# A change to a kernel

A Trainium2 kernel in Tile. Each change is traced through the code before it is run; then its result is given, and at the end why.

## The inputs

From the reference program:

~~~python
D_MODEL = 1024
BATCH = 1
SEQ = 1024
DEPTH = 2
N_MIXERS = 2
N_A_LAYERS = (DEPTH + 1) // 2
N_B_LAYERS = DEPTH // 2
NORM_EPS = 1e-5
D_FF = 4 * D_MODEL
N_MOD = 6
S5_WIDTH = D_MODEL
S5_GROUP = 16
S5_GROUPS = S5_WIDTH // S5_GROUP
S5_STATE = 64
S5_CHUNK = 128
S5_DT_MIN = 0.001
S5_DT_MAX = 0.1
M2_D_INNER = 2 * D_MODEL
M2_HEADDIM = 64
M2_HEADS = M2_D_INNER // M2_HEADDIM
M2_GROUPS = 4
M2_HPG = M2_HEADS // M2_GROUPS
M2_STATE = 128
M2_CONV = 4
M2_CHUNK = 128
M2_CONV_DIM = M2_D_INNER + 2 * M2_GROUPS * M2_STATE
M2_IN_DIM = M2_D_INNER + M2_CONV_DIM + M2_HEADS
M2_DT_MIN = 0.001
M2_DT_MAX = 0.1
kernel_name = 'hybrid_s5_ssd_adaln_trunk'
~~~

The reference program's inputs, by name, type and shape:

~~~text
x: float32 [1, 1024, 1024]
c: float32 [1, 1024]
ada_w: float32 [2, 1024, 6144]
ada_b: float32 [2, 6144]
norm_mix_g: float32 [2, 1024]
norm_mlp_g: float32 [2, 1024]
mlp_w1: float32 [2, 1024, 4096]
mlp_w2: float32 [2, 4096, 1024]
s5_w_in: float32 [1, 1024, 1024]
s5_lambda_re: float32 [1, 64, 64]
s5_lambda_im: float32 [1, 64, 64]
s5_log_dt: float32 [1, 64]
s5_b_re: float32 [1, 64, 64, 16]
s5_b_im: float32 [1, 64, 64, 16]
s5_c_re: float32 [1, 64, 16, 64]
s5_c_im: float32 [1, 64, 16, 64]
s5_d: float32 [1, 1024]
s5_w_glu: float32 [1, 1024, 2048]
s5_b_glu: float32 [1, 2048]
m2_w_in: float32 [1, 1024, 5152]
m2_conv_w: float32 [1, 4, 3072]
m2_conv_b: float32 [1, 3072]
m2_dt_bias: float32 [1, 32]
m2_a_log: float32 [1, 32]
m2_d: float32 [1, 32]
m2_norm_g: float32 [1, 2048]
m2_w_out: float32 [1, 2048, 1024]
final_norm_g: float32 [1024]
~~~

## The kernel

This version passes the check below. Parts that the changes do not touch are left out, as marked.

~~~python
import math
import struct
from contextlib import ExitStack
from types import SimpleNamespace
import concourse.bass as bass
import concourse.tile as tile
from concourse import mybir
from concourse.masks import make_identity
from concourse._compat import with_exitstack
F32 = mybir.dt.float32
F32R = mybir.dt.float32r
I32 = mybir.dt.int32
AF = mybir.ActivationFunctionType
ALU = mybir.AluOpType
PSUM = bass.MemoryType.PSUM
DRAM = bass.MemoryType.DRAM
P = 128
D = 1024
L = 1024
HT = 512
KT = D // P
EARLY = 5
DOWN = "b11", "t3", "t2", "b22", "t1", "t4", "b21"
UPS = 14
EPS = 1e-5
MAGIC = 12582912.0
TWO_PI = 6.283185
C_ADAB = 0
C_GMIX = 96
C_GMLP = 112
C_GFIN = 128
C_BGLU = 136
C_CONVW = 152
C_CONVB = 248
C_D = 272
C_NG = 288
C_N = 304
def bits(v):
    return struct.unpack("I", struct.pack("f", v))[0]
def unbits(v):
    return struct.unpack("f", struct.pack("I", v))[0]
def half_of(half):
    return slice(half * HT, half * HT + HT)
def blk(i, n=P):
    return slice(i * n, i * n + n)
def psum(K):
    K.turn += 1
    i = K.turn % (6 if K.wide else 4)
    if i >= 4:
        return K.pw.tile([P, 512], F32, tag="pw", name="pd")
    return (K.ps if i < 2 or not K.psb else K.psb).tile([P, 512], F32, tag="ps", name="pd")
def psw(K):
    return K.pw.tile([P, 512], F32, tag="pw", name="pm")
def tmp(K, name):
    return K.tmp.tile([P, 512], F32, tag="t", bufs=6, name=name)
def split(K, hi, lo, src):
    K.nc.scalar.copy(hi, src)
    K.nc.vector.tensor_tensor(lo, src, hi.bitcast(F32), op=ALU.subtract)
def unit(K, src, n=1024):
    return unit_of(K, unit_raw(K, src, n), n)
def unit_raw(K, src, n=1024):
    raw = K.raw.tile([P, 1024], F32, tag="raw", name="raw")[:, 0:n]
    K.nc.sync.dma_start(raw, src)
    return raw
def unit_of(K, raw, n=1024):
    K.wturn = (K.wturn + 1) % len(K.wring)
    wt = K.wring[K.wturn]
    hi = wt.tile([P, 1024], F32R, tag="whi", name="whi")[:, 0:n]
    lo = wt.tile([P, 1024], F32R, tag="wlo", name="wlo")[:, 0:n]
    split(K, hi, lo, raw)
    return hi, lo
def unit_ring(K, *pools):
    K.wring, K.wturn = list(pools), -1
def mm3(K, ps, terms, start=True, stop=True, more=False):
    n = len(terms)
    for i, (wh, wl, xh, xl) in enumerate(terms):
        K.nc.tensor.matmul(ps, wh, xh, start=start and i == 0, stop=False, skip_group_check=more)
        K.nc.tensor.matmul(ps, wh, xl, start=False, stop=False, skip_group_check=more)
        K.nc.tensor.matmul(ps, wl, xh, start=False, stop=stop and i == n - 1, skip_group_check=more)
def project(K, u, h, half, p=None, ks=range(KT)):
    p = p or psum(K)
    wh, wl = u
    terms = [(wh[:, blk(k)], wl[:, blk(k)], *h[k][half]) for k in ks]
    mm3(K, p, terms, ks[0] == 0, ks[-1] == KT - 1)
    return p
def rsqrt(K, y, v):
    V = K.nc.vector
    n = v.shape[1]
    i = K.tmp.tile([P, n], I32, tag="rsi", name="rsi")
    t = K.tmp.tile([P, n], F32, tag="rst", name="rst")
    V.tensor_scalar(i, v.bitcast(I32), 1, None, op0=ALU.logical_shift_right)
# ... lines 92 to 95 left out
        V.tensor_tensor(t, t, v, op=ALU.mult)
        V.scalar_tensor_tensor(y, t, 1.5, yy, op0=ALU.add, op1=ALU.mult)
        yy = y
def pss(K):
    return K.pss.tile([P, 512], F32, tag="pss", name="pn")
def spread(K, y, bank=pss):
    pb = bank(K)
    for j in range(4):
        K.nc.tensor.matmul(pb[:, blk(j)], y[:, j:j + 1].to_broadcast([P, P]), K.ident, start=True, stop=True)
    return pb
def rstd_half(K, xs, bank=pss, between=lambda: None):
    nc = K.nc
    ss = tmp(K, "ss")
    for k, xa in enumerate(xs):
        if k == 0:
            nc.scalar.activation(ss, xa, AF.Square)
        else:
            sq = tmp(K, "sq")
            nc.scalar.activation(sq, xa, AF.Square)
# ... lines 115 to 118 left out
    v = K.tmp.tile([P, 4], F32, tag="rsv", name="rsv")
    nc.vector.tensor_scalar(v, pt[:, 0:4], 1.0 / D, EPS, op0=ALU.mult, op1=ALU.add)
    y = K.tmp.tile([P, 4], F32, tag="rsy", name="rsy")
    rsqrt(K, y, v)
    between()
    return spread(K, y, bank)
def rstd_first(K, x, load):
    nc = K.nc
# ... lines 127 to 134 left out
    v = K.tmp.tile([P, 8], F32, tag="rfv", name="rfv")
    nc.vector.tensor_scalar(v, pt[:, 0:8], 1.0 / D, EPS, op0=ALU.mult, op1=ALU.add)
    y = K.tmp.tile([P, 8], F32, tag="rfy", name="rfy")
    rsqrt(K, y, v)
    return [spread(K, y[:, f * 4:f * 4 + 4], psw) for f in range(2)]
def norm_steps(K, x, half, each, bank, order):
    nc = K.nc
    ss = K.br.tile([P, HT], F32, tag="ss", name="ss", bufs=1)
    for n, k in enumerate(order):
        if n == 0:
            nc.scalar.activation(ss, x[k][half], AF.Square)
        else:
            sq = tmp(K, "sq")
            nc.scalar.activation(sq, x[k][half], AF.Square)
            nc.vector.tensor_tensor(ss, ss, sq, op=ALU.add)
        yield
    yield
    pt = bank(K)
    for j in range(4):
        nc.tensor.matmul(pt[:, j:j + 1], ss[:, blk(j)], K.ones, start=True, stop=True)
    v = K.tmp.tile([P, 4], F32, tag="rsv", name="rsv")
    nc.vector.tensor_scalar(v, pt[:, 0:4], 1.0 / D, EPS, op0=ALU.mult, op1=ALU.add)
    y = K.tmp.tile([P, 4], F32, tag="rsy", name="rsy")
    rsqrt(K, y, v)
    for _ in range(4):
        yield
    pb = spread(K, y, bank)
    yield
    for k in order:
        each(k, pb)
        yield
def norm_tile(K, x, h, pb, G, sh):
    t = tmp(K, "nt")
    K.nc.vector.scalar_tensor_tensor(t, x, G, pb, op0=ALU.mult, op1=ALU.mult)
    shift_split(K, t, h, sh)
def shift_split(K, t, h, sh):
    hi, lo = h
    K.nc.scalar.activation(hi, t, AF.Identity, bias=sh)
    K.nc.vector.scalar_tensor_tensor(lo, t, sh, hi.bitcast(F32), op0=ALU.add, op1=ALU.subtract)
def h_tile(K, k, half, s, dtype=F32R):
    nm = f"h{k}{half}{'hl'[s]}"
    return K.hp.tile([P, HT], dtype, tag=nm, name=nm)
def h_half(K, h, half):
    for k in range(KT):
        h[k][half] = (h_tile(K, k, half, 0), h_tile(K, k, half, 1))
def h_new():
    return [[None, None] for _ in range(KT)]
def x_tiles(pool, order=range(KT)):
    x = h_new()
    for k in order:
        for f in range(2):
            x[k][f] = pool.tile([P, HT], F32, tag=f"x{k}{f}", name=f"x{k}{f}")
    return x
def x_load(K, x, src, ks=range(KT)):
    for k in ks:
        for f in range(2):
            K.nc.sync.dma_start(x[k][f], src[k, :, half_of(f)])
def together(main, other, ratio):
    for _ in main:
        for _ in range(ratio):
            next(other, None)
def drain(gen):
    for _ in gen:
        pass
def mod_rows(K, pool, c):
    nc = K.nc
    t = K.raw.tile([P, 1024], F32, tag="raw", name="craw")
    nc.sync.dma_start(t, c.to_broadcast([P, D]))
    K.cond = pool.tile([P, D], F32, name="cond")
    nc.scalar.activation(K.cond, t, AF.Tanh, scale=0.5)
    nc.vector.scalar_tensor_tensor(K.cond, K.cond, 1.0, t, op0=ALU.add, op1=ALU.mult)
def mod_setup(K):
    nc = K.nc
    cc, tc = K.tmp.tile([P, 8], F32, tag="cc", name="cc"), K.tmp.tile([P, 8], F32, tag="ct", name="ct")
    nc.sync.dma_start(cc, K.io.ccol)
    nc.scalar.activation(tc, cc, AF.Tanh, scale=0.5)
    K.condc = K.const.tile([P, 8], F32, name="condc")
    nc.vector.scalar_tensor_tensor(K.condc, tc, 1.0, cc, op0=ALU.add, op1=ALU.mult)
    K.mod = K.const.tile([P, 96], F32, name="mod")
    K.G = K.const.tile([P, 32], F32, name="G")
def mod_block(K, ada, i, j):
    nc = K.nc
    o = i * 48 + j * 8
    acc = K.tmp.tile([P, 8], F32, tag="macc", name="macc")
# ... lines 219 to 226 left out
    if j in (1, 4):
        s = i * 2 + (j == 4)
        g0 = (C_GMLP if j == 4 else C_GMIX) + i * 8
        nc.vector.scalar_tensor_tensor(
            K.G[:, s * 8:s * 8 + 8], m, 1.0, K.cst[:, g0:g0 + 8], op0=ALU.add, op1=ALU.mult
        )
    yield
def mod_dot(K, w, acc):
    pool, bufs = (K.adap, K.nada) if K.adap else (K.raw, 4)
    r = pool.tile([P, 1024], F32, tag="ada" if K.adap else "raw", name="ada", bufs=bufs)
    K.nc.sync.dma_start(r, w)
    K.nc.vector.scalar_tensor_tensor(r, r, 1.0, K.cond, op0=ALU.mult, op1=ALU.mult, accum_out=acc)
def columns(K, rows, n):
    nc = K.nc
    row = K.wt.tile([P, 1024], F32, tag="whi", name="row")
    for f, r in enumerate(rows):
        nc.scalar.copy(row[0:1, half_of(f)], r[0:1])
    pt = pss(K)
    for j in range(n):
        nc.tensor.matmul(pt[:, j:j + 1], row[0:1, blk(j)], K.ones[0:1], start=True, stop=True)
    return pt
def mod_shift(K, w):
    nc = K.nc
    rows = [psum(K), psum(K)]
    for k in range(KT):
        r = K.adap.tile([P, 1024], F32, tag="ada", name="ada", bufs=K.nada)
        nc.sync.dma_start(r, w[k])
        for f in range(2):
            nc.tensor.matmul(
                rows[f][0:1], K.condc[:, k:k + 1], r[:, half_of(f)], start=k == 0, stop=k == KT - 1
            )
        yield
    pt = columns(K, rows, 8)
    nc.vector.scalar_tensor_tensor(
        K.mod[:, 0:8], pt[:, 0:8], 0.5, K.cst[:, C_ADAB:C_ADAB + 8], op0=ALU.mult, op1=ALU.add
    )
def mod_gate(K, ada, k):
    V = K.nc.vector
    acc = K.tmp.tile([P, 1], F32, tag="mac1", name="mac1")
    mod_dot(K, ada[0, 16 + k], acc)
    m = K.mod[:, 16 + k:17 + k]
    V.scalar_tensor_tensor(m, acc, 0.5, K.cst[:, C_ADAB + 16 + k:C_ADAB + 17 + k], op0=ALU.mult, op1=ALU.add)
    V.tensor_scalar(K.g1h[:, k:k + 1], m, 0.5, None, op0=ALU.mult)
def mods(K, ada, i, js):
    for j in js:
        yield from mod_block(K, ada, i, j)
def modv(K, i, j):
    return K.mod[:, i * 48 + j * 8:i * 48 + j * 8 + 8]
def up_save(K, x, half, save):
    for k in range(KT):
        K.nc.gpsimd.dma_start(save[k, :, half_of(half)], x[k][half])
def up_first(K, x, G, sh, save):
    nc, V = K.nc, K.nc.vector
    h = h_new()
    h_half(K, h, 0)
    up_save(K, x, 0, save)
    pb = rstd_half(K, [x[k][0] for k in range(KT)])
    for k in range(KT):
        t, (hi, lo) = x[k][0], h[k][0]
        V.scalar_tensor_tensor(t, t, G[:, k:k + 1], pb, op0=ALU.mult, op1=ALU.mult)
        nc.scalar.activation(hi, t, AF.Identity, bias=sh[:, k:k + 1])
        V.scalar_tensor_tensor(lo, t, sh[:, k:k + 1], hi.bitcast(F32), op0=ALU.add, op1=ALU.subtract)
    return SimpleNamespace(b11=[h[k][0] for k in range(4)], b21=[h[4 + k][0] for k in range(4)])
def up_second(K, pan, pool, x, G, sh, save):
    nc, V = K.nc, K.nc.vector
    def panel(nm):
        return [
            tuple(pool.tile([P, HT], F32R, tag=f"{nm}{j}{s}", name=f"{nm}{j}{s}") for s in "hl") for j in range(4)
        ]
    pan.b22 = [(h_tile(K, 4 + j, 1, 0), h_tile(K, 4 + j, 1, 1)) for j in range(4)]
    pan.t1 = [(h_tile(K, j, 1, 0), h_tile(K, j, 1, 1)) for j in range(4)]
    pan.t4, pan.t3, pan.t2 = panel("t4"), panel("t3"), panel("t2")
    up_save(K, x, 1, save)
    dsh = K.tmp.tile([P, 4], F32, tag="dsh", name="dsh")
    V.tensor_tensor(dsh, sh[:, 4:8], sh[:, 0:4], op=ALU.subtract)
    pb = rstd_half(K, [x[k][1] for k in range(KT)])
    for _ in range(4):
        yield
    for j in range(4):
        t11, t12, t21, t22 = x[j][0], x[j][1], x[4 + j][0], x[4 + j][1]
        for k in (j, 4 + j):
            V.scalar_tensor_tensor(x[k][1], x[k][1], G[:, k:k + 1], pb, op0=ALU.mult, op1=ALU.mult)
        V.tensor_tensor(t11, t12, t11, op=ALU.subtract)
        t2 = tmp(K, "t2")
        V.scalar_tensor_tensor(t2, t22, sh[:, 4 + j:5 + j], t11, op0=ALU.add, op1=ALU.subtract)
        split(K, *pan.t2[j], t2)
        V.scalar_tensor_tensor(t21, t21, sh[:, 4 + j:5 + j], t2, op0=ALU.add, op1=ALU.subtract)
        yield
    for j in range(4):
        t12, t22 = x[j][1], x[4 + j][1]
        V.scalar_tensor_tensor(t12, t22, dsh[:, j:j + 1], t12, op0=ALU.add, op1=ALU.subtract)
        split(K, *pan.t3[j], t12)
        if j % 2:
            yield
    for j in range(4):
        split(K, *pan.t1[j], x[j][0])
    yield
    for j in range(4):
        split(K, *pan.t4[j], x[4 + j][0])
    yield
    for j in range(4):
        shift_split(K, x[4 + j][1], pan.b22[j], sh[:, 4 + j:5 + j])
    yield
    yield
def of_pair(m):
    i = m // 2 * 4 + m % 2
    return i, i + 2
class Up:
    def __init__(self, K, w1, bscr, sscr, cscr):
        self.K, self.w1, self.bscr, self.sscr, self.cscr = K, w1, bscr, sscr, cscr
    def bank(self, m):
        K = self.K
        return (K.ps if m % 4 < 2 else K.psb).tile([P, 512], F32, tag="ps", name="px")
    def second_bank(self):
        return self.K.pw.tile([P, 512], F32, tag="pw", name="pv")
    def product(self, p, u, o, panel, start):
        w = [a[:, o:o + HT] for a in u]
        mm3(self.K, p, [(w[0][:, blk(j)], w[1][:, blk(j)], *panel[j]) for j in range(4)], start, more=True)
    def held(self, p, name, to=None):
        t = tmp(self.K, name)
        if to is None:
            self.K.nc.scalar.copy(t, p)
        else:
            self.K.nc.vector.tensor_tensor(t, to, p, op=ALU.add)
        return t
    def act(self, t, p=None, on_act=False):
        nc = self.K.nc
        if p is not None:
            nc.vector.tensor_tensor(t, t, p, op=ALU.add)
        if on_act:
            nc.scalar.activation(t, t, AF.Relu)
            nc.scalar.activation(t, t, AF.Square)
        else:
            nc.vector.scalar_tensor_tensor(t, t, 0.0, t, op0=ALU.max, op1=ALU.mult)
        return t
    def put(self, nm, m, t):
        self.K.nc.gpsimd.dma_start(self.bscr[DOWN.index(nm)][m // 2][m % 2], t)
    def minus(self, nm, m, a, b, to=None):
        t = to if to is not None else self.K.to.tile([P, HT], F32, tag="tt", name="tt", bufs=4)
        self.K.nc.vector.tensor_tensor(t, a, b, op=ALU.subtract)
        self.put(nm, m, t)
        return t
    def early(self, m, pan):
        nc = self.K.nc
        u0 = unit(self.K, self.w1[of_pair(m)[0]])
        X, Z = self.bank(m), self.second_bank()
        self.product(X, u0, 0, pan.b11, True)
        s1 = self.held(X, "s1")
        nc.gpsimd.dma_start(self.sscr[m], s1)
        self.product(Z, u0, HT, pan.b21, True)
        nc.gpsimd.dma_start(self.cscr[m], self.act(self.held(Z, "s1z", s1), None, True))
    def rows(self, m, pool, late):
        K, V, g = self.K, self.K.nc.vector, SimpleNamespace()
        r0, r1 = [unit_raw(K, self.w1[i]) for i in of_pair(m)]
        g.u0 = unit_of(K, r0) if late else None
        a22 = pool.tile([P, 1024], F32R, tag="br", name="a22", bufs=2)
        g.a22 = a22[:, 0:HT], a22[:, HT:]
        split(K, *g.a22, r1[:, HT:])
        V.tensor_tensor(r1[:, HT:], r1[:, 0:HT], r1[:, HT:], op=ALU.add)
        V.tensor_tensor(r1[:, 0:HT], r0[:, 0:HT], r1[:, 0:HT], op=ALU.subtract)
        V.tensor_tensor(r0[:, 0:HT], r1[:, HT:], r0[:, 0:HT], op=ALU.subtract)
        V.tensor_tensor(r0[:, HT:], r0[:, HT:], r0[:, 0:HT], op=ALU.subtract)
        g.u1 = unit_of(K, r0)
        g.u2 = unit_of(K, r1)
        return g
    def pair(self, m, g, pan, ahead):
        K = self.K
        X = self.bank(m)
        if g.u0:
            s = None
            self.product(X, g.u0, 0, pan.b11, True)
            b12 = self.held(X, "s1")
            Z = self.second_bank()
            self.product(Z, g.u0, HT, pan.b21, True)
        else:
            s, b12 = tmp(K, "s"), tmp(K, "b12")
            K.nc.sync.dma_start(s, self.sscr[m])
            K.nc.sync.dma_start(b12, self.cscr[m])
        self.product(X, g.u1, 0, pan.t2, not g.u0)
        s2 = self.held(X, "s2", s)
        W = self.second_bank()
        self.product(W, g.u2, 0, pan.t3, True)
        s7 = self.held(W, "s7", s)
        if g.u0:
            self.act(b12, Z)
        ahead()
        self.product(X, g.u2, HT, pan.t1, False)
        b21 = self.act(s7, X, not g.u0)
        self.put("b21", m, b21)
        self.product(W, g.a22, 0, pan.t4, False)
        b22 = self.act(s2, W, not g.u0)
        self.put("b22", m, b22)
        self.minus("t3", m, b22, b12)
        self.product(X, g.u1, HT, pan.b22, False)
        if s is None:
            b11 = tmp(K, "r")
            K.nc.scalar.activation(b11, X, AF.Relu)
            self.act(b11)
        else:
            b11 = self.act(s, X, True)
        self.put("b11", m, b11)
        t1 = self.minus("t1", m, b12, b11, b12)
        t2 = self.minus("t2", m, b22, t1)
        self.minus("t4", m, b21, t2)
def mlp_down(K, pool, x, bscr, w2, gate, xscr, mid, extra):
    nc, V = K.nc, K.nc.vector
    held = [h_tile(K, p % 8, 0, p // 8, F32) for p in range(16)]
    A11, A12, A21, A22 = range(4)
    def block(s, a, i):
        return w2[s, i, :, a * 256:a * 256 + 256].rearrange("i p c -> p i c")
    def raw_w(q, s, after):
        if q == 0:
            for j in range(2):
                if after is not None:
                    nc.scalar.copy(held[2 * s + j][:, 0:1], after)
                d = held[2 * s + j].rearrange("p (i c) -> p i c", i=2)
                nc.sync.dma_start(d, block(s, A11, slice(2 * j, 2 * j + 2)))
            return None
        raws = []
        for a in ((A21,), (A22,), (A12,), (A21, A22), (A22,), (A12,))[q - 1]:
            t = K.raw.tile([P, 1024], F32, tag="raw", name="raw")
            nc.sync.dma_start(t.rearrange("p (i c) -> p i c", i=4), block(s, a, slice(0, 4)))
            raws.append(t)
        return raws
    def raw_b(q, s):
        if q == 0:
            t = K.raw.tile([P, 1024], F32, tag="raw", name="br")
        else:
            t = (K.wz, pool)[s // 2 % 2].tile([P, 1024], F32, tag="br", name="br", bufs=2)
        t = t.rearrange("p (a t) -> p a t", a=2)
        nc.sync.dma_start(t, bscr[q][s].rearrange("a p t -> p a t"))
        return t
    def split_w(q, s, raw):
        wt = K.wring[(K.wturn + 1) % len(K.wring)]
        hd = held[2 * s:2 * s + 2]
        if q == 4:
            V.tensor_tensor(raw[0], raw[0], raw[1], op=ALU.add)
        if q > 2:
            return unit_of(K, raw[0])
        K.wturn = (K.wturn + 1) % len(K.wring)
        hi = wt.tile([P, 1024], F32R, tag="whi", name="whi")
        lo = wt.tile([P, 1024], F32R, tag="wlo", name="wlo")
        for j in range(2):
            c = half_of(j)
            if q == 1:
                V.tensor_tensor(hd[j], hd[j], raw[0][:, c], op=ALU.subtract)
            elif q == 2:
                V.tensor_tensor(hd[j], raw[0][:, c], hd[j], op=ALU.subtract)
            split(K, hi[:, c], lo[:, c], hd[j])
        return hi, lo
    def split_w3(s, raw):
        for j in range(2):
            c = half_of(j)
            V.tensor_tensor(raw[:, c], raw[:, c], held[2 * s + j], op=ALU.subtract)
    def split_b(s, t):
        b = []
        for j in range(2):
            k = (2 * s + j) % 8
            b.append((h_tile(K, k, 1, 0), h_tile(K, k, 1, 1)))
            split(K, *b[j], t[:, j])
        return b
    steps = [(q, s) for q in range(7) for s in range(8)]
    raws, ready = {}, {}
    def load(n, after=None):
        if n < len(steps):
            raws[n] = raw_w(*steps[n], after), raw_b(*steps[n])
    def prepare(n):
        if n < len(steps):
            q, s = steps[n]
            w, b = raws.pop(n)
            if q == 3:
                split_w3(s, w[0])
            ready[n] = split_w(q, s, w), split_b(s, b)
    def evacuate(q, i, p):
        def add(m, f):
            V.scalar_tensor_tensor(x[m][f], p, gate[:, m:m + 1], x[m][f], op0=ALU.mult, op1=ALU.add)
        a, b = 2 * i, 2 * i + 1
        for m, f in (
            ((a, 1),), ((b, 0), (b, 1)), ((b, 1),), ((a, 0),), ((b, 0), (a, 0)), ((b, 1),), ((a, 1),)
        )[q]:
            add(m, f)
    def banks(q):
        if q in (0, 6):
            return [(K.ps if i < 2 else K.psb).tile([P, HT], F32, tag="ps", name="py") for i in range(4)]
        if q in (1, 3, 5):
            return [psw(K) if i < 3 else pss(K) for i in range(4)]
    for n in range(3):
        load(n)
# ... lines 515 to 517 left out
    X = None
    back = [(k, 1) for k in range(0, KT, 2)] + [(k, f) for k in range(1, KT, 2) for f in range(2)]
    back += [(k, 0) for k in range(0, KT, 2)]
    for n, (q, s) in enumerate(steps):
        if q == 6 and s == 4:
            break
        (wh, wl), b = ready.pop(n)
# ... lines 525 to 531 left out
        if s == 0:
            X = X if q == 4 or q == 2 else banks(q)
            if q == 0:
                first = X
            if q in (2, 4):
                X = first
        for j in range(2):
            for i in range(4):
                c = blk(2 * i + j)
                mm3(
                    K, X[i], [(wh[:, c], wl[:, c], *b[j])],
                    q not in (2, 4) and s == 0 and j == 0, s == 7 and j == 1, more=True,
                )
        if s == 7:
            for i in range(4):
                evacuate(q, i, X[i])
        if q == 4 and s == 7:
            norms = mid(0, lambda K: K.ps.tile([P, 512], F32, tag="ps", name="pn"), range(KT))
# ... lines 550 to 552 left out
        if q == 0:
            extra()
        if q not in (4, 5):
            extra()
    drain(norms)
# ... lines 558 to 561 left out
    for i in range(4):
        next(norms)
    last = [ready.pop(n + s) for s in range(4)]
    for i in range(4):
        for s, ((wh, wl), b) in enumerate(last):
            for j in range(2):
                c = blk(2 * i + j)
                mm3(K, X[i], [(wh[:, c], wl[:, c], *b[j])], False, s == 3 and j == 1, more=True)
        evacuate(6, i, X[i])
        next(norms)
    drain(norms)
def accumulate(K, us, a, f, m, x, gate, to=None):
    p = psum(K)
    wh, wl = us[m // 2]
    o = (m % 2) * 4
    mm3(K, p, [(wh[:, blk(o + k)], wl[:, blk(o + k)], *a[f, k]) for k in range(4)])
    o = (to or x)[m][f]
    K.nc.vector.scalar_tensor_tensor(o, p, gate[:, m:m + 1], x[m][f], op0=ALU.mult, op1=ALU.add)
def exp_acc(K, pool, x, n, minus_one=False):
    V = K.nc.vector
    def T(nm, dt=F32):
        return pool.tile([P, n], dt, tag=f"ea_{nm}{n}", bufs=1, name=f"ea_{nm}")
# ... lines 584 to 586 left out
    V.tensor_scalar(k, xc, 1.4426950408889634, MAGIC, op0=ALU.mult, op1=ALU.add)
    V.tensor_scalar(k, k, MAGIC, None, op0=ALU.subtract)
# ... lines 589 to 591 left out
    V.tensor_scalar(p, r, fact[8], fact[7], op0=ALU.mult, op1=ALU.add)
    for i in range(6, 0, -1):
        V.tensor_tensor(p, p, r, op=ALU.mult)
        V.tensor_scalar(p, p, fact[i], None, op0=ALU.add)
    V.tensor_tensor(p, p, r, op=ALU.mult)
    V.tensor_scalar(k, k, 127.0, None, op0=ALU.add)
    V.tensor_copy(ki, k)
    V.tensor_scalar(ki, ki, 23, None, op0=ALU.logical_shift_left)
    s = ki.bitcast(F32)
    V.tensor_tensor(p, p, s, op=ALU.mult)
    V.tensor_tensor(e, p, s, op=ALU.add)
    if not minus_one:
        return e
    m1 = T("m1")
    V.scalar_tensor_tensor(m1, s, -1.0, p, op0=ALU.add, op1=ALU.add)
    return e, m1
def sines(K, out, t, turn, bias, u):
    V = K.nc.vector
    V.tensor_scalar(u, t, turn, MAGIC, op0=ALU.add, op1=ALU.add)
    V.scalar_tensor_tensor(u, u, MAGIC, t, op0=ALU.subtract, op1=ALU.subtract)
    K.nc.scalar.activation(out, u, AF.Sin, bias=bias, scale=-TWO_PI)
def s5_tables(K, keep, pool, Lm):
    nc, V, S = K.nc, K.nc.vector, SimpleNamespace()
    def T(nm, n=64):
        return pool.tile([P, n], F32, name=nm, tag=nm, bufs=1)
    def KT_(nm, n=64):
        return keep.tile([P, n], F32, name=nm, tag=nm, bufs=1)
# ... lines 619 to 624 left out
        V.tensor_scalar(b, t, TWO_PI, None, op0=ALU.mult)
# ... lines 626 to 633 left out
    V.tensor_tensor(a, re, dt, op=ALU.mult)
    V.tensor_tensor(th, im, dt, op=ALU.mult)
# ... lines 636 to 638 left out
    V.tensor_scalar(k, k, MAGIC, None, op0=ALU.subtract)
# ... lines 640 to 646 left out
    mag = pool.tile([P, 64, 9], F32, name="mag", tag="mag", bufs=1)
# ... lines 648 to 653 left out
    it = pool.tile([P, 132], I32, name="iti", tag="iti", bufs=1)
# ... lines 655 to 657 left out
    ph = pool.tile([P, 64, 9], F32, name="ph", tag="ph", bufs=1)
# ... lines 659 to 665 left out
    for nm in "12":
        r = keep.tile([P, 64, 9], F32, name="R" + nm, tag="R" + nm, bufs=1)
        u = pool.tile([P, 64, 9], F32, name="su", tag="su", bufs=1)
        sines(K, r, ph, *o[nm], u)
        V.tensor_tensor(r, r, mag, op=ALU.mult)
        S.R.append(r)
    S.phi, kk = KT_("phi"), T("phik")
    V.tensor_scalar(kk, rt, 8.0, MAGIC, op0=ALU.mult, op1=ALU.add)
    V.tensor_scalar(kk, kk, MAGIC, None, op0=ALU.subtract)
    V.scalar_tensor_tensor(S.phi, rt, 8.0, kk, op0=ALU.mult, op1=ALU.subtract)
    s2, nr, ni = T("s2"), T("nr"), T("ni")
    nc.scalar.activation(s2, rt, AF.Sin, scale=TWO_PI / 2)
    nc.scalar.activation(ni, rt, AF.Sin, scale=TWO_PI)
    V.tensor_tensor(s2, s2, s2, op=ALU.mult)
    V.tensor_tensor(s2, s2, m1, op=ALU.mult)
    V.scalar_tensor_tensor(nr, s2, -2.0, em1, op0=ALU.mult, op1=ALU.add)
    V.tensor_tensor(ni, ni, m1, op=ALU.mult)
    den, t = T("den"), T("dent")
    V.tensor_tensor(den, re, re, op=ALU.mult)
    V.tensor_tensor(t, im, im, op=ALU.mult)
    V.tensor_tensor(den, den, t, op=ALU.add)
    V.reciprocal(den, den)
    S.q = []
    for x1, y1, op in ((nr, ni, ALU.add), (ni, nr, ALU.subtract)):
        q, t2 = KT_(f"q{len(S.q)}"), T(f"qt{len(S.q)}")
        V.tensor_tensor(q, x1, re, op=ALU.mult)
        V.tensor_tensor(t2, y1, im, op=ALU.mult)
        V.tensor_tensor(q, q, t2, op=op)
        V.tensor_tensor(q, q, den, op=ALU.mult)
        S.q.append(q)
    S.d = KT_("s5d")
    nc.sync.dma_start(S.d[0:16], K.io.s5_d)
    return S
def s5_front(K, S, pool, outp, m):
    nc, V, io = K.nc, K.nc.vector, K.io
    def TT(o, a, b, op):
        V.tensor_tensor(o, a, b, op=op)
    def T(shape, tag, bufs=1):
        return pool.tile(shape, F32, name=tag, tag=tag, bufs=bufs)
    BC = T([P, 4, 8, 16], "BC", 2)
# ... lines 706 to 715 left out
    V.tensor_scalar(Cs, Cs, S.sgn, None, op0=ALU.mult)
    def cplx(out, X, Y1, Y2, qs):
        sh = [P, 4, 16, 8]
        t = T(sh, "ct")
        out = out[:, qs]
        TT(out, X[:, 0, qs].unsqueeze(3).to_broadcast(sh), Y1[:, qs].unsqueeze(2).to_broadcast(sh), ALU.mult)
        TT(t, X[:, 1, qs].unsqueeze(3).to_broadcast(sh), Y2[:, qs].unsqueeze(2).to_broadcast(sh), ALU.mult)
        TT(out, out, t, ALU.add)
    R1, R2 = [r[:, gs, :] for r in S.R]
    G = SimpleNamespace()
    G.ET = outp.tile([P, 8, 16, 8], F32, name="ET", tag="ET", bufs=2)
    G.Fa = outp.tile([P, 8, 16, 8], F32, name="Fa", tag="Fa", bufs=3)
# ... lines 728 to 737 left out
    kp = K.raw.tile([P, 1024], F32, tag="raw", name="kp")[0:16].rearrange("p (t g h) -> p t g h", t=8, g=8)
# ... lines 739 to 757 left out
def s5_back(K, S, G, pool, outp, m):
    nc, V = K.nc, K.nc.vector
    def T(shape, tag, bufs=1):
        return pool.tile(shape, F32, name=tag, tag=tag, bufs=bufs)
    def O(shape, tag, bufs=2):
        return outp.tile(shape, F32, name=tag, tag=tag, bufs=bufs)
    M = T([P, 1024], "M")
# ... lines 765 to 782 left out
    V.tensor_scalar(u, t, MAGIC, None, op0=ALU.add)
    V.scalar_tensor_tensor(u, u, MAGIC, t, op0=ALU.subtract, op1=ALU.subtract)
    nc.scalar.activation(t, u, AF.Abs)
    G.co, G.si = [], []
    for qd in range(2):
# ... lines 788 to 790 left out
        nc.scalar.activation(co, t[:, qs], AF.Sin, scale=-TWO_PI, bias=S.quarter)
        G.co.append(co)
        G.si.append(si)
def s5_uproj(K, h, w):
    nc = K.nc
    ahead = unit(K, w[0])
    for m in range(KT):
        u = ahead
        if m < KT - 1:
            ahead = unit(K, w[m + 1])
        us = K.raw.tile([P, 1024], F32, tag="raw", name="us").rearrange("p (s c) -> p s c", s=8)
        for f in range(2):
# ... lines 803 to 808 left out
def s5_main(K, S, G, outp, m):
    nc, V = K.nc, K.nc.vector
    def TT(o, a, b, op):
        V.tensor_tensor(o, a, b, op=op)
    def quad(t):
        return t.rearrange("p (g c) -> p g c", g=4)
    U = outp.tile([P, 8, 128], F32, tag="U", name="U", bufs=2)
    nc.sync.dma_start(U, K.uscr[m].rearrange("(g h) s c -> (h s) g c", h=16))
    for qd in range(2):
# ... lines 818 to 828 left out
        for g in range(4):
# ... lines 830 to 832 left out
            )
        r1, r2 = qa, qb
        TT(r1, qb, G.co[qd], ALU.mult)
        TT(r2, qb, G.si[qd], ALU.mult)
        py = psw(K)
        for g in range(4):
            gg = qd * 4 + g
            o = py[:, blk(g)]
            later = py[:, g * P + 1:g * P + P]
            nc.tensor.matmul(o, G.M[:, gg].rearrange("p h t -> p (h t)"), U[:, gg, :], start=True, stop=False)
            for F, r in ((G.Fa, r1), (G.Fb, r2)):
                nc.tensor.matmul(
                    later, F[:, gg].rearrange("p h t -> p (h t)"), r[:, g, 0:127], start=False, stop=F is G.Fb
                )
        gy = tmp(K, "gy")
# ... lines 848 to 850 left out
def s5_gather(K, g, m):
    nc, V = K.nc, K.nc.vector
    t = K.raw.tile([P, 1024], F32, tag="raw", name="gfm").rearrange("p (t c) -> p t c", t=8)
    nc.sync.dma_start(t, K.gscr[m].rearrange("g h t c -> (g h) t c"))
    for f in range(2):
        g[m][f] = (h_tile(K, m, f, 0), h_tile(K, m, f, 1))
        hi, lo = [a.rearrange("p (c t) -> p t c", t=8) for a in g[m][f]]
        src = t[:, :, blk(f, 64)]
        nc.scalar.copy(hi, src)
        V.tensor_tensor(lo, src, hi.bitcast(F32), op=ALU.subtract)
def glu_units(K, w, m):
    return [unit(K, w[i]) for i in (m, 8 + m)]
def glu(K, x, src, g, w, us, begun, ada, mid):
    nc, V = K.nc, K.nc.vector
    bg = K.cst[:, C_BGLU:C_BGLU + 16]
    for mg in range(4):
        for i in range(2):
            mod_gate(K, ada, 2 * mg + i)
            x_load(K, x, src, [2 * mg + i])
        for f, i in sorted(((f, i) for i in range(2) for f in range(2)), key=lambda t: t[mg < 3]):
            m = 2 * mg + i
            pv, pg = begun[f] if m == 0 else (None, None)
            ks = range(EARLY if m == 0 else 0, KT)
            pv = project(K, us[2 * i], g, f, pv, ks)
            pg = project(K, us[2 * i + 1], g, f, pg, ks)
# ... lines 876 to 879 left out
            V.tensor_tensor(x[m][f], x[m][f], y, op=ALU.add)
            if mg == 3 and i == 1:
                mid(f)
        if mg == 2:
# ... lines 884 to 887 left out
def ssd_setup(K, keep, pool, h):
    nc, V, S, io = K.nc, K.nc.vector, SimpleNamespace(), K.io
    def TT(o, a, b, op):
        V.tensor_tensor(o, a, b, op=op)
    def T(nm, sh=(P, 256), dt=F32):
        return pool.tile(list(sh), dt, name=nm, tag=nm, bufs=1)
    def KP(nm, sh=(P, 256)):
        return keep.tile(list(sh), F32, name=nm, tag=nm, bufs=1)
# ... lines 896 to 923 left out
    V.tensor_scalar(z, e, 2.0, None, op0=ALU.add)
# ... lines 925 to 933 left out
    V.scalar_tensor_tensor(S.dt, v, 0.0, p, op0=ALU.max, op1=ALU.add)
# ... lines 935 to 954 left out
    TT(S.ddt, S.ddt, S.dt, ALU.mult)
    rows = T("rows")
    nc.scalar.copy(rows, pr[:, 0:256])
    for i in range(2):
        nc.sync.dma_start(K.csr[blk(i), :], rows[:, blk(i)])
    yield S
def ssd_proj(K, pool, h, g):
    nc, V, io = K.nc, K.nc.vector, K.io
    def start(i):
        cr = pool.tile([P, 3 + L], F32, tag="cr", name="cr", bufs=2)
        acc = pool.tile([P, L], F32, tag="cacc", name="cacc", bufs=2)
        V.memset(cr[:, 0:3], 0.0)
        return i, unit(K, io.w_xbc[i]), cr, acc
    def half(t, f):
        i, u, cr, acc = t
        p = project(K, u, h, f)
        nc.scalar.copy(cr[:, 3 + f * HT:3 + f * HT + HT], p)
        nc.scalar.activation(acc[:, half_of(f)], p, AF.Identity, scale=K.cw[:, i, 3:4], bias=K.cb[:, i:i + 1])
    order = [16 + g, 20 + g] + [g * 4 + j for j in range(4)]
    begun = [start(i) for i in order[0:2]] if g == 0 else []
    for t in begun:
        half(t, 0)
    if begun:
        yield
    for n, i in enumerate(order):
        if n < len(begun):
            t = begun[n]
        else:
            t = start(i)
            half(t, 0)
# ... lines 985 to 1005 left out
def ssd_group(K, S, pool, g):
    nc, V = K.nc, K.nc.vector
    dcol = K.cst[:, C_D:C_D + 16]
    def TT(o, a, b, op):
        V.tensor_tensor(o, a, b, op=op)
    def T(nm, sh, bufs=1):
        return pool.tile(sh, F32, name=nm, tag=nm, bufs=bufs)
    prev = None
    for c in range(8):
# ... lines 1015 to 1032 left out
        for r in range(8):
            if r < K.nact:
                nc.scalar.activation(Lm[:, r, :], cb[:, r, :], AF.Relu, bias=S.cs[:, c0 + r:c0 + r + 1], scale=-1.0)
            else:
                V.tensor_scalar(Lm[:, r, :], cb[:, r, :], S.ncs[:, c0 + r:c0 + r + 1], 0.0, op0=ALU.add, op1=ALU.min)
        if K.nact:
# ... lines 1039 to 1048 left out
        py = psw(K)
# ... lines 1050 to 1077 left out
        if c < 7:
# ... lines 1079 to 1081 left out
            if c == 0:
                nc.scalar.copy(new, pst)
            else:
                TT(
                    new.rearrange("p (r q) -> p r q", r=8), prev.rearrange("p (r q) -> p r q", r=8),
# ... lines 1087 to 1091 left out
def ssd_out(K, x, src, gate, x1, mid):
    nc, V = K.nc, K.nc.vector
    ng = K.cst[:, C_NG:C_NG + 16]
    def begin(g):
        if g == 3:
            K.wturn = -1
        us = [unit(K, K.io.w_out[g * 4 + i]) for i in range(4)]
        v = K.tmp.tile([P, 8], F32, tag="ov", name="ov")
        y = K.tmp.tile([P, 8], F32, tag="oy", name="oy")
        V.tensor_scalar(v, K.ssq[:, blk(g, 8)], 1.0 / 512, 4 * EPS, op0=ALU.mult, op1=ALU.add)
        rsqrt(K, y, v)
        return g, us, y, {}
    def rows(t, f):
        g, _, y, _ = t
        pb = spread(K, y[:, f * 4:f * 4 + 4])
        for j in range(4):
            yr = tmp(K, "yr")
            nc.sync.dma_start(yr, K.yscr[g * 4 + j, :, half_of(f)])
            V.scalar_tensor_tensor(yr, yr, ng[:, g * 4 + j:g * 4 + j + 1], pb, op0=ALU.mult, op1=ALU.mult)
            yield j, yr
    def half(t, f, it=None):
        for j, yr in it or rows(t, f):
            t[3][f, j] = (h_tile(K, j, f, 0), h_tile(K, j, f, 1))
            split(K, *t[3][f, j], yr)
    t = begin(0)
    ahead = list(rows(t, 0))
    yield
    half(t, 0, ahead)
    half(t, 1)
    for g in range(4):
        _, us, _, a = t
        for f in range(2):
            for m in range(KT):
                if g == 0 and m == 0:
                    for k in range(KT):
                        nc.sync.dma_start(x[k][f], src[k, :, half_of(f)])
                if m % 2 == 0:
                    yield g, f, m
                accumulate(K, us, a, f, m, x, gate, x1 if g == 3 else None)
            if g == 3:
                mid(f)
            elif f == 0:
                yield g, f, KT
                t = begin(g + 1)
                half(t, 0)
            else:
                half(t, 1)
@with_exitstack
def trunk(ctx: ExitStack, tc: tile.TileContext, io, out):
    nc = tc.nc
    K = SimpleNamespace(nc=nc, tc=tc, io=io, turn=-1, psb=None, wide=False, adap=None, nada=2, nact=7)
    def perm(name, **kw):
        return ctx.enter_context(tc.tile_pool(name=name, **kw))
    K.const = perm("const", bufs=1)
    K.tmp = perm("tmp", bufs=2)
    K.raw = perm("raw", bufs=4)
    K.wt = perm("wt", bufs=2)
    unit_ring(K, K.wt)
    K.pw = perm("pw", bufs=3, space=PSUM)
    K.hp = perm("hp", bufs=1)
    dr = perm("dr", bufs=1, space=DRAM)
    def scr(name, shape):
        return dr.tile(shape, F32, name=name)
    K.uscr = scr("uscr", [8, P, 8, 128])
    K.kscr = [scr(f"kscr{i}", [16, 8, 2048]) for i in range(2)]
    K.gscr = scr("gscr", [8, 8, 16, 8, 128])
    K.csr = scr("csr", [256, P])
    K.xscr = scr("xscr", [24, P, L])
    K.zscr = scr("zscr", [16, P, L])
    K.yscr = scr("yscr", [16, P, L])
    K.rscr = scr("rscr", [8, P, L])
    K.bscr = [[[scr(f"b{i}{q}{s}", [2, P, HT]) for s in range(8)] for q in range(7)] for i in range(2)]
    K.cscr = scr("cscr", [UPS, P, HT])
    K.sscr = scr("sscr", [UPS, P, HT])
    K.hscr = [scr(f"hscr{i}", [8, P, L]) for i in range(2)]
    def right(name, n=1):
        return tc.alloc_tile_pool(name=name, bufs=n, side="right", reuse_waits="tile")
    def banks(name, n):
        return tc.alloc_tile_pool(name=name, bufs=n, space=PSUM, reuse_waits="tile")
    def left(name, n=1):
        return tc.alloc_tile_pool(name=name, bufs=n, reuse_waits="tile")
    def mlp(i, x, xa, up, pan, gate, mid, cond=None, mods=(), gates=()):
        mods, gates = iter(mods), iter(gates)
        K.wz = right("wz" + str(i), 2)
        unit_ring(K, K.wt, K.wt, K.wy, K.wz, K.wz)
        for t in ("whi", "wlo"):
            K.wz.tile([P, 1024], F32R, tag=t, name=t, bufs=2)
        rows = up.rows(0, K.wz, False)
        K.to = right("to" + str(i))
        for m in range(16):
            ahead = []
            up.pair(m, rows, pan, lambda: m < 15 and ahead.append(up.rows(m + 1, K.wz, m + 1 >= UPS)))
            rows = ahead and ahead[0]
            if m >= 4:
                next(gates, None)
        K.to.release()
        K.tp.release()
        xl = left("xl" + str(i))
        x = x_tiles(xl)
        K.br = right("br" + str(i))
        K.adap = K.br if cond else None
        mlp_down(
            K, K.br, x, K.bscr[i], io.w2[i], gate, K.hscr[i], lambda *a: mid(x, *a), lambda: next(mods, None)
        )
        drain(mods)
        K.adap = None
        K.br.release()
        K.wz.release()
        xl.release()
    K.cst = K.const.tile([P, C_N], F32, name="cst")
    nc.sync.dma_start(K.cst, io.cst)
    mod_setup(K)
    K.ident = K.const.tile([P, P], F32, name="ident")
    make_identity(nc, K.ident)
    K.ones = K.const.tile([P, 1], F32, name="ones")
    nc.vector.memset(K.ones, 1.0)
    K.g1h = K.const.tile([P, 8], F32, name="g1h")
    K.bgh = K.const.tile([P, 8], F32, name="bgh")
    nc.vector.tensor_scalar(K.bgh, K.cst[:, C_BGLU + 8:C_BGLU + 16], 0.5, None, op0=ALU.mult)
    conv = K.const.tile([P, 120], F32, name="conv")
    nc.vector.tensor_scalar(conv, K.cst[:, C_CONVW:C_CONVW + 120], 0.5, None, op0=ALU.mult)
    K.cw = conv[:, 0:96].rearrange("p (i t) -> p i t", t=4)
    K.cb = conv[:, 96:120]
    K.ssq = K.const.tile([P, 32], F32, name="ssq")
    K.wide = False
    K.ps, K.pss = banks("ps", 2), banks("pss5", 3)
    keep5 = tc.alloc_tile_pool(name="keep5", bufs=1, reuse_waits="tile")
    xp = right("x0")
    mod_rows(K, xp, io.c)
    x0 = [xp.tile([P, 1024], F32, tag=f"x0{k}", name=f"x0{k}") for k in range(KT)]
    x = [[t[:, half_of(f)] for f in range(2)] for t in x0]
    t5 = right("tab5")
    Lm = t5.tile([P, 3, 64], F32, name="lam", tag="lam", bufs=1)
    nc.sync.dma_start(Lm, io.lam.rearrange("a p g -> p a g"))
    K.adap, K.nada = right("md"), 8
    pb = rstd_first(K, x, lambda k: nc.sync.dma_start(x0[k], io.x[k]))
    shift, scale = mod_shift(K, io.ada0), mod_block(K, io.ada, 0, 1)
    for k in range(KT):
        next(scale)
        if k >= 4:
            next(shift)
    drain(shift)
    h = h_new()
    for f in range(2):
        h_half(K, h, f)
        for k in range(KT):
            nc.vector.scalar_tensor_tensor(x[k][f], x[k][f], K.G[:, k:k + 1], pb[f], op0=ALU.mult, op1=ALU.mult)
        for k in range(KT):
            shift_split(K, x[k][f], h[k][f], K.mod[:, k:k + 1])
    K.adap.release()
    K.adap, K.nada = None, 2
    S = s5_tables(K, keep5, t5, Lm)
    t5.release()
    xp.release()
    gen5 = right("gen5")
    main5 = right("main5")
    g = h_new()
    up = s5_uproj(K, h, io.s5_w_in)
    G = {}
    def front(m):
        if m < 8:
            G[m] = s5_front(K, S, gen5, main5, m)
    def back(m):
        if m < 8:
            s5_back(K, S, G[m], gen5, main5, m)
    next(up)
    next(up)
    z = tmp(K, "kz")[:, 0:448]
    nc.vector.memset(z, 0.0)
    for ks in K.kscr:
        before = ks[:, :, 0:896].rearrange("h s (r x) -> (h s) r x", r=2)
        nc.sync.dma_start(before, z.unsqueeze(1).to_broadcast([P, 2, 448]))
    front(0)
    back(0)
    next(up)
    next(up)
    front(1)
    for m in range(8):
        mn = s5_main(K, S, G[m], main5, m)
        next(mn)
        next(up, None)
        drain(mn)
        back(m + 1)
        front(m + 2)
        next(up, None)
        if m == 6:
            us = glu_units(K, io.s5_w_glu, 0)
    K.pss.release()
    K.psb, K.pss = banks("psb", 2), banks("pss", 1)
# ... lines 1281 to 1285 left out
    K.wy, K.wx = left("wy"), left("wx0", 2)
    unit_ring(K, K.wt, K.wt, K.wx, K.wx, K.wy)
    K.wturn = 1
# ... lines 1289 to 1293 left out
    K.wide = True
# ... lines 1295 to 1297 left out
    def entry(i, x, G, sh):
        up = Up(K, io.w1[i], K.bscr[i], K.sscr, K.cscr)
        def mid(f):
            if f == 0:
                up.pan = up_first(K, x, G, sh, K.hscr[i])
            else:
                K.wx.release()
                K.tp = left("tp" + str(i))
                unit_ring(K, K.wt, K.wt, K.wy)
                m = 0
                for _ in up_second(K, up.pan, K.tp, x, G, sh, K.hscr[i]):
                    up.early(m, up.pan)
                    m += 1
                assert m == UPS
        return up, mid
    up, mid = entry(0, x, K.G[:, 8:16], modv(K, 0, 3))
    for _ in glu(K, x, io.x, g, io.s5_w_glu, us, begun, io.ada, mid):
        for _ in range(6):
# ... lines 1316 to 1320 left out
    h1 = h_new()
    def mid(x, f, bank, order):
        G, sh = K.G[:, 16:24], modv(K, 1, 0)
        def each(k, pb):
            h1[k][f] = (h_tile(K, k, f, 0), h_tile(K, k, f, 1))
            norm_tile(K, x[k][f], h1[k][f], pb, G[:, k:k + 1], sh[:, k:k + 1])
            nc.gpsimd.dma_start(K.rscr[k, :, half_of(f)], x[k][f])
        return norm_steps(K, x, f, each, bank, order)
    mlp(0, x, xa, up, up.pan, modv(K, 0, 5), mid, True, mod1, gate0)
    cond.release()
    K.wx = left("wx1", 2)
    unit_ring(K, K.wt, K.wt, K.wx, K.wx, K.wy)
    K.wide = False
    h = h1
    keep1 = right("keep1")
    cp = right("conv")
    pr = ssd_proj(K, cp, h, 0)
    t1 = right("tab1")
    setup = ssd_setup(K, keep1, t1, h)
    next(pr)
    next(setup)
    for _ in range(4):
        next(pr)
    S = next(setup)
    for _ in range(8):
        next(pr)
    drain(setup)
    t1.release()
    sp = right("ssd")
    def upto(pr, n):
        for left in pr:
            if left <= n:
                return
# ... lines 1354 to 1358 left out
    h_mix = h
    up, mid = entry(1, x1, K.G[:, 24:32], modv(K, 1, 3))
    outs = ssd_out(K, x, K.rscr, modv(K, 1, 2), x1, mid)
    for gr in range(1, 4):
# ... lines 1363 to 1383 left out
    K.wide = True
# ... lines 1385 to 1388 left out
    xa.release()
    def final(x, f, bank, order):
        def each(k, pb):
            t = tmp(K, "ot")
            gf = K.cst[:, C_GFIN + k:C_GFIN + k + 1]
            nc.vector.scalar_tensor_tensor(t, x[k][f], gf, pb, op0=ALU.mult, op1=ALU.mult)
            nc.sync.dma_start(out[k, :, half_of(f)], t)
        return norm_steps(K, x, f, each, bank, order)
    mlp(1, x1, xa, up, up.pan, modv(K, 1, 5), final)
    for p in (K.wy, K.pss, K.psb, K.ps):
        p.release()
def layout(i):
    import numpy as np
    def units(w):
        m = w.shape[1] // P
        return w.reshape(KT, P, m, P).transpose(2, 1, 0, 3).reshape(m, P, 1024)
    def pairs(w):
        n = w.shape[0] // 512
        return w.reshape(n, 4, P, 4, 2, P).transpose(0, 3, 2, 4, 1, 5).reshape(n, 4, P, 1024)
    def cols(v):
        return v.reshape(-1, P).T
    def both(a):
        return np.concatenate([a, a], axis=0)
    def states(re, im):
        o = np.stack([both(re.transpose(1, 0, 2)), both(im.transpose(1, 0, 2))], 1)
        return o.reshape(P, 2, 8, 8, 16).transpose(2, 0, 1, 3, 4)
# ... lines 1415 to 1421 left out
    a = {
# ... lines 1423 to 1436 left out
        "s5_d": i["s5_d"][0].reshape(64, 16).T,
        "s5_w_in": units(i["s5_w_in"][0]),
        "s5_w_glu": units(i["s5_w_glu"][0]),
        "w1": np.stack([units(w) for w in i["mlp_w1"]]),
        "w2": np.stack([pairs(w) for w in i["mlp_w2"]]),
        "w_z": units(w_in[:, :2048]),
        "w_xbc": units(w_in[:, 2048:5120]),
        "w_dt": w_in[:, 5120:].reshape(KT, P, 32).transpose(1, 0, 2).reshape(P, 256),
        "w_out": pairs(i["m2_w_out"][0]).reshape(16, P, 1024),
# ... lines 1446 to 1449 left out
def kernel(**inputs):
    import numpy as _np
    import concourse.bacc as _bacc
    from concourse.bass_utils import run_bass_kernel_spmd as _run
    nc = _bacc.Bacc("TRN2", target_bir_lowering=False, num_devices=1)
    arrays = layout({k: _np.asarray(v) for k, v in inputs.items()})
    io = SimpleNamespace()
    for name, a in arrays.items():
        setattr(io, name, nc.dram_tensor(f"in_{name}", a.shape, mybir.dt.from_np(a.dtype), kind="ExternalInput").ap())
    out = nc.dram_tensor("out", (KT, P, L), F32, kind="ExternalOutput").ap()
# ... lines 1460 to 1464 left out
~~~

## The check

Each version is built for the chip and then run in the instruction-level simulator with its race detector on. The run must end, and the outputs must be finite and agree with the reference within bounds. A version can fail by a data race, a semaphore race, a deadlock, NaN or inf, wrong values, a read of memory that it has not written, or a refusal by the build. The simulator fills memory that was never written with NaN and refuses most reads of bytes that still belong to an earlier tile. Tile gives a tile its slot at its first write; tiles of one tag take their slots in the order in which the code first writes them, while other ready work may be reordered; a deadlock over slots is found when the kernel is built.

## Change 1, to the kernel above

~~~diff
--- before.py
+++ after.py
@@ -375,9 +375,9 @@
         nc.gpsimd.dma_start(self.sscr[m], s1)
         self.product(Z, u0, HT, pan.b21, True)
         nc.gpsimd.dma_start(self.cscr[m], self.act(self.held(Z, "s1z", s1), None, True))
-    def rows(self, m, pool, late):
-        K, V, g = self.K, self.K.nc.vector, SimpleNamespace()
-        r0, r1 = [unit_raw(K, self.w1[i]) for i in of_pair(m)]
+    def sums(self, m, pool, late):
+        K, V, g = self.K, self.K.nc.vector, SimpleNamespace(m=m)
+        r0, r1 = g.raws = [unit_raw(K, self.w1[i]) for i in of_pair(m)]
         g.u0 = unit_of(K, r0) if late else None
         a22 = pool.tile([P, 1024], F32R, tag="br", name="a22", bufs=2)
         g.a22 = a22[:, 0:HT], a22[:, HT:]
@@ -386,48 +386,54 @@
         V.tensor_tensor(r1[:, 0:HT], r0[:, 0:HT], r1[:, 0:HT], op=ALU.subtract)
         V.tensor_tensor(r0[:, 0:HT], r1[:, HT:], r0[:, 0:HT], op=ALU.subtract)
         V.tensor_tensor(r0[:, HT:], r0[:, HT:], r0[:, 0:HT], op=ALU.subtract)
-        g.u1 = unit_of(K, r0)
-        g.u2 = unit_of(K, r1)
         return g
-    def pair(self, m, g, pan, ahead):
-        K = self.K
-        X = self.bank(m)
+    def units(self, g):
+        g.u1 = unit_of(self.K, g.raws[0])
+        g.u2 = unit_of(self.K, g.raws[1])
+    def begin(self, g, pan):
+        K, m = self.K, g.m
+        g.X = self.bank(m)
         if g.u0:
-            s = None
-            self.product(X, g.u0, 0, pan.b11, True)
-            b12 = self.held(X, "s1")
-            Z = self.second_bank()
+            g.s, Z = None, self.second_bank()
+            self.product(g.X, g.u0, 0, pan.b11, True)
+            g.b12 = self.held(g.X, "s1")
             self.product(Z, g.u0, HT, pan.b21, True)
         else:
-            s, b12 = tmp(K, "s"), tmp(K, "b12")
-            K.nc.sync.dma_start(s, self.sscr[m])
-            K.nc.sync.dma_start(b12, self.cscr[m])
-        self.product(X, g.u1, 0, pan.t2, not g.u0)
-        s2 = self.held(X, "s2", s)
-        W = self.second_bank()
-        self.product(W, g.u2, 0, pan.t3, True)
-        s7 = self.held(W, "s7", s)
+            g.s = tmp(K, "s")
+            K.nc.sync.dma_start(g.s, self.sscr[m])
+        self.product(g.X, g.u1, 0, pan.t2, not g.u0)
+        g.s2 = self.held(g.X, "s2", g.s)
+        g.W = self.second_bank()
+        self.product(g.W, g.u2, 0, pan.t3, True)
+        g.s7 = self.held(g.W, "s7", g.s)
         if g.u0:
-            self.act(b12, Z)
-        ahead()
-        self.product(X, g.u2, HT, pan.t1, False)
-        b21 = self.act(s7, X, not g.u0)
-        self.put("b21", m, b21)
-        self.product(W, g.a22, 0, pan.t4, False)
-        b22 = self.act(s2, W, not g.u0)
-        self.put("b22", m, b22)
-        self.minus("t3", m, b22, b12)
-        self.product(X, g.u1, HT, pan.b22, False)
-        if s is None:
+            self.act(g.b12, Z)
+    def middle(self, g, pan):
+        K, m = self.K, g.m
+        if not g.u0:
+            g.b12 = self.K.to.tile([P, HT], F32, tag="b12", name="b12", bufs=2)
+            K.nc.sync.dma_start(g.b12, self.cscr[m])
+        self.product(g.X, g.u2, HT, pan.t1, False)
+        g.b21 = self.act(g.s7, g.X, not g.u0)
+        self.put("b21", m, g.b21)
+        self.product(g.W, g.a22, 0, pan.t4, False)
+        g.b22 = self.act(g.s2, g.W, not g.u0)
+        self.put("b22", m, g.b22)
+        self.minus("t3", m, g.b22, g.b12)
+    def last(self, g, pan):
+        self.product(g.X, g.u1, HT, pan.b22, False)
+    def finish(self, g):
+        K, m = self.K, g.m
+        if g.s is None:
             b11 = tmp(K, "r")
-            K.nc.scalar.activation(b11, X, AF.Relu)
+            K.nc.scalar.activation(b11, g.X, AF.Relu)
             self.act(b11)
         else:
-            b11 = self.act(s, X, True)
+            b11 = self.act(g.s, g.X, True)
         self.put("b11", m, b11)
-        t1 = self.minus("t1", m, b12, b11, b12)
-        t2 = self.minus("t2", m, b22, t1)
-        self.minus("t4", m, b21, t2)
+        t1 = self.minus("t1", m, g.b12, b11, g.b12)
+        t2 = self.minus("t2", m, g.b22, t1)
+        self.minus("t4", m, g.b21, t2)
 def mlp_down(K, pool, x, bscr, w2, gate, xscr, mid, extra):
     nc, V = K.nc, K.nc.vector
     held = [h_tile(K, p % 8, 0, p // 8, F32) for p in range(16)]
@@ -1176,14 +1182,24 @@
         unit_ring(K, K.wt, K.wt, K.wy, K.wz, K.wz)
         for t in ("whi", "wlo"):
             K.wz.tile([P, 1024], F32R, tag=t, name=t, bufs=2)
-        rows = up.rows(0, K.wz, False)
+        now, done = up.sums(0, K.wz, False), None
+        up.units(now)
         K.to = right("to" + str(i))
-        for m in range(16):
-            ahead = []
-            up.pair(m, rows, pan, lambda: m < 15 and ahead.append(up.rows(m + 1, K.wz, m + 1 >= UPS)))
-            rows = ahead and ahead[0]
+        for m in range(17):
+            ahead = up.sums(m + 1, K.wz, m + 1 >= UPS) if m < 15 else None
+            if now:
+                up.begin(now, pan)
+            if done:
+                up.last(done, pan)
+            if ahead:
+                up.units(ahead)
+            if done:
+                up.finish(done)
+            if now:
+                up.middle(now, pan)
             if m >= 4:
                 next(gates, None)
+            now, done = ahead, now
         K.to.release()
         K.tp.release()
         xl = left("xl" + str(i))
~~~

### Trace

Step 1. The hunks, in order.
- `rows` becomes `sums`: same raw loads, `u0` when late, `a22`, and the four Vector sums. It now stores `g.raws` and `g.m` and no longer makes `u1`, `u2`.
- `units(g)`: makes `u1`, `u2` from `g.raws` (tags `whi`, `wlo`, ring of five).
- `begin`: takes X from `bank(m)`, Z and W from `pw`, and tiles of tag "t" (`s` or `s1`, then `s2`, `s7`).
- `middle`: early pairs load `b12` into a new tag `b12` of `K.to`, bufs=2; then the t1 and t4 products, `b21`, `b22`, t3.
- `last`: product b22 on X. `finish`: `b11`, t1, t2, t4, with tag "t" tile `r` for late pairs.
- `mlp`: the loop runs 17 trips and overlaps pair m with the tail of pair m-1.

Step 2. Who writes the new names before they are read? `g.raws` is set in `sums`, and `units` follows in the same trip. `g.X`, `g.s`, `g.s2`, `g.W` and `g.s7` are set in `begin`. `g.b12` is set in `begin` when late and in `middle` otherwise. `g.b21` and `g.b22` are set in `middle`, and `finish` runs one trip later. On trip 0 `done` is None, on trip 15 `ahead` is None, and on trip 16 `now` is None while `done` is pair 15. All 16 pairs are finished. In `begin` the line `g.s, Z = None, self.second_bank()` makes `s7 = self.held(g.W, "s7", g.s)` a plain copy for late pairs, as before. The names close.

Step 3. Does the order of the accumulations on X survive? For an early pair: t2 with start=True, s2 held, t1 added, b21 read, then the b22 product added and b11 read. For a late pair b11, t2, t1, b22 are added in the same sequence. The only newcomer between t1 and b22 of one pair is `begin` of the next pair, which uses another slot: `(K.ps if m % 4 < 2 else K.psb)` gives ps for 0 and 1, psb for 2 and 3, two bufs each. X(4) reuses a slot of X(0), whose finish was in trip 1. W and Z use `pw`, bufs=3; in trip 14 Z(14) and W(14) are wanted while W(13) ended in middle(13). Two live tiles never share a bank, so a zero region is not cleared under an open group. The PSUM order closes.

Step 4. Weight ring `K.wt, K.wt, K.wy, K.wz, K.wz`, five slots per tag. Each new unit goes to the pool of the one five earlier. Trip 1: units(2) makes u1(2) in a fresh slot and u2(2) in that of u2(0), done in middle(0). Trip 3: u1(4) takes u2(1), done in middle(1); u2(4) takes u1(2), read by last(2) just before. Trip 13: u0(14) in `sums` takes u2(11), long done; u1(14) takes u1(12), read by last(12) earlier in the trip; u2(14) takes u2(12).

Trip 14: `sums(15)` writes u0(15), whose slot is that of u1(13). Its last reader is `up.last(done, pan)` of pair 13, later in the same trip. Is this a cycle? The copy into u0(15) must await those matmuls, and the dependent writes of r0 must await the copy. begin(14) and last(13) need u0(14), u1(14), u2(14) and u1(13), all already written, and tag "t" tiles, which `sums` does not use. Other ready work may be scheduled past the blocked copy, so this place by itself yields no cycle, only a stall.

Step 5. Other tags of `sums`. `a22` has bufs=2: a22(m+1) is written while a22(m) waits for middle(m), and a22(m-1) ended in the previous trip. Raw tiles, bufs=4: r0 and r1 of the next pair are consumed by `units` in the same trip, before the gate step. `b12` with bufs=2 holds pairs m-1 and m: finish(m-1) precedes middle(m), so two are enough. These hold.

Step 6. Tag "t", made by `tmp` with `bufs=6`. Early trips first. Pair m takes `s`, `s2`, `s7` in begin(m). `act(g.s7, ...)` and `act(g.s2, ...)` work in place, so b21 and b22 are those same tiles, read by t4 and t2 in finish(m), one trip later; `s` is read in finish(m) too. Trip 5: s, s2, s7 of pair 4 are live while begin(5) writes three more. That is six of six. finish(4) takes no new tile, because `b11 = self.act(g.s, g.X, True)` reuses s. Trip 5 closes with no slot spare.

Step 7. The late pairs. `m + 1 >= UPS` with `UPS = 14` makes pairs 14 and 15 late, with `g.s` None. Trip 14: begin(14) writes `s1` (kept as b12), `s2`, `s7`; pair 13's three are still live, six in all. finish(13) is an early finish, takes nothing new and frees three. middle(14) works in place.

Trip 15: begin(15) writes s1, s2, s7 of pair 15 beside b12, s2, s7 of pair 14. Six slots are full. Then `up.finish(done)` for pair 14 meets `if g.s is None: b11 = tmp(K, "r")`, a seventh tile of tag "t".

Can any of the six be freed before r is first written?
- b12(14) is read by `self.minus("t1", m, g.b12, b11, g.b12)`, which needs b11, that is r.
- s2(14) is b22, read by t2, which needs t1.
- s7(14) is b21, read by t4, which needs t2.
- s1(15), s2(15) and s7(15) are all read in finish(15), which starts with its own `r`, later in the same tag.
Tiles of one tag are first written in code order, so r(14) cannot come before the three of begin(15), and r(15) cannot come before r(14). Every holder waits for r(14), and r(14) waits for a holder. No reordering of other work helps. The suspicion is confirmed as a cycle over slots.

In the older code the late pair held s1, s2, s7 and r, four in all, and pair m finished before pair m+1 began, so this sum was new.

Step 8. Remaining places. The gates are advanced once more (trips 4 to 16, 13 times); `next(gates, None)` tolerates an empty iterator, and the making of gate0 is in left-out lines. `K.to` grows by two 2 KiB tiles per partition; the whole total cannot be formed from the printed lines, and the growth is small. `K.to.release()` and `K.tp.release()` still follow the loop, after finish(15).

Step 9. Weighing. The slot cycle in trip 15 of the first `mlp` is independent of timing and rests only on printed lines: `bufs=6` against seven tiles live together. It should be found when the kernel is built, before any simulation. A refusal for space is a lesser possibility. The late u0(15) write is only a stall. The forecast is a deadlock over the slots of tag "t".

Verdict before the run: it deadlocks (chance of passing: 4 in 100).

### Result

The version deadlocked.

~~~text
DeadlockException: Deadlock detected!
Tile r_6466 (needed by I-6467, InstActivation from kernel.py::429) is waiting for a slot of tag 't' of pool 'tmp' (bufs=6); all of that tag's slots are held by s1_6285, s1_6409, s2_6311, s2_6435, s7_6326, s7_6450.
Tile py_6637 (needed by I-6645, InstMatmult from kernel.py::77) is waiting for a slot of tag 'ps' of pool 'psb' (bufs=2); all of that tag's slots are held by px_6271, px_6395.
Tile h01h_6734 (needed by I-6736, InstTensorCopy from kernel.py::57) is waiting for a slot of tag 'h01h' (without tag= or offset=, a tile's tag is its name) of pool 'hp' (bufs=1); all of that tag's slots are held by h01h_6593.
Tile h11h_6738 (needed by I-6740, InstTensorCopy from kernel.py::57) is waiting for a slot of tag 'h11h' (without tag= or offset=, a tile's tag is its name) of pool 'hp' (bufs=1); all of that tag's slots are held by h11h_6597.
Tile h21h_6786 (needed by I-6788, InstTensorCopy from kernel.py::57) is waiting for a slot of tag 'h21h' (without tag= or offset=, a tile's tag is its name) of pool 'hp' (bufs=1); all of that tag's slots are held by h21h_6607.
Tile h31h_6790 (needed by I-6792, InstTensorCopy from kernel.py::57) is waiting for a slot of tag 'h31h' (without tag= or offset=, a tile's tag is its name) of pool 'hp' (bufs=1); all of that tag's slots are held by h31h_6611.
Tile whi_6780 (needed by I-6782, InstTensorCopy from kernel.py::57) is waiting for a slot of tag 'whi' (without tag= or offset=, a tile's tag is its name) of pool 'wz0' (bufs=2); all of that tag's slots are held by whi_6587, whi_6728.
Tile whi_6833 (needed by I-6835, InstTensorCopy from kernel.py::57) is waiting for a slot of tag 'whi' (without tag= or offset=, a tile's tag is its name) of pool 'wt' (bufs=2); all of that tag's slots are held by whi_6601, whi_6621.
[cut]
~~~

## Trying a fix

Step 7 found this cycle. In the message's first line r_6466 is r(14), and s1_6285, s2_6311, s7_6326 belong to pair 14 and s1_6409, s2_6435, s7_6450 to pair 15. The late r needs a slot outside tag "t"; tag b12 of K.to idles by then.

~~~diff
--- before.py
+++ after.py
@@ -426,5 +426,5 @@
         K, m = self.K, g.m
         if g.s is None:
-            b11 = tmp(K, "r")
+            b11 = K.to.tile([P, HT], F32, tag="b12", name="r", bufs=2)
             K.nc.scalar.activation(b11, g.X, AF.Relu)
             self.act(b11)
~~~

Tag "t" now peaks at six in trip 15. The two late r tiles take the b12 slots of pairs 12 and 13, whose last uses are in finish(12) and finish(13), before finish(14). K.to is released after finish(15), and no slot is added. The remaining risks are the space of the enlarged K.to in either mlp and a fault hidden behind the deadlock; the weight slots recounted close, so passing is likely. Chance of passing: 86 in 100.

The patched version passed the check.

The pass confirms that moving the late `r` to tag `b12` ends the deadlock, and that the enlarged `K.to` fits and no hidden fault fails the check; the patched version was not run on a chip. The patch cures the fault for the check and keeps the pipelined loop whole. It adds the order that the two late `r` tiles wait for the `b12` tiles of pairs 12 and 13, which `finish` has already used. By the same count, a seventh slot in `tmp` would also break the cycle, at the price of space; that version was not run, and the printed lines do not show whether it fits.

## Why change 1 failed

The deciding rule is that tiles of one tag are first written in code order, so the late `r` can neither overtake the tiles of the next `begin` nor be followed by a later `r` before its own write. It comes from the stated rules of the check. Before the change, pair m finished before pair m+1 took any tile of tag "t", and that kept a late pair at four.

On a chip. The build stops while the instructions are being ordered, so no program exists and nothing reaches a chip.

The trace in hindsight. The forecast was right, by the real cause. Step 7 decided it: six slots full after `begin` of pair 15, then `r` as the seventh, with the reader that must wait for `r` found for each holder. Step 6 supplied the count of early pairs, which fill six and take no new tile. Recounted and found correct: the five-slot weight ring at trips 3, 13 and 14, and the 13 gate steps. The patched version bears out that the late `u0` write of step 4 makes no cycle and that the space growth of step 8, two 2 KiB tiles of `K.to`, fits. Step 8 rested partly on left-out lines for `gate0`.

To carry over. When a loop is pipelined so that one iteration's start precedes the previous one's finish, count the live tiles of each shared tag for every kind of iteration, and include any tile that the delayed finish itself allocates.
